# A change to a kernel

A Trainium2 kernel in raw Bass. Each change is traced through the code before it is run; then its result is given, and at the end why.

## The inputs

From the reference program:

~~~python
D_MODEL = 1024
BATCH = 1
SEQ = 256
DEPTH = 1
MIX_WIDTH = D_MODEL
SGU_GROUPS = 4
SGU_CH = D_MODEL // 8
SGU_WIDTH = SGU_GROUPS * SGU_CH
CHUNK = 128
DIFF_HEADS = 4
DIFF_QK_DIM = D_MODEL // 16
DIFF_V_DIM = 2 * DIFF_QK_DIM
DIFF_QK_WIDTH = DIFF_HEADS * 2 * DIFF_QK_DIM
DIFF_WIDTH = DIFF_HEADS * DIFF_V_DIM
Q_BLOCK = 128
IN_WIDTH = 2 * SGU_WIDTH + 2 * DIFF_QK_WIDTH + DIFF_WIDTH
MEM_LEN = 256
MEM_HEADS = 4
MEM_HEAD_DIM = D_MODEL // MEM_HEADS
MEM_WIDTH = MEM_HEADS * MEM_HEAD_DIM
N_GROUPS = 4
EXPERTS_PER_GROUP = 8
N_EXPERTS = N_GROUPS * EXPERTS_PER_GROUP
TOP_K = 2
D_EXPERT = D_MODEL // 2
EXPERT_BLOCK = 128
RMS_EPS = 1e-6
LN_EPS = 1e-5
N_MIXERS = 2
ATT_HEADS = 8
ATT_HEAD_DIM = D_MODEL // ATT_HEADS
MOBA_BLOCK = 256
MOBA_TOPK = 3
MOBA_QUERY_CHUNK = 32
MLSTM_HEADS = 8
MLSTM_DV = D_MODEL // MLSTM_HEADS
MLSTM_DQK = MLSTM_DV // 2
MLSTM_CHUNK = 64
GATE_SOFTCAP = 15.0
D_FF = 4 * D_MODEL
N_ATTN_LAYERS = (DEPTH + N_MIXERS - 1) // N_MIXERS
def setup_inputs(seed=0):
    out = dict(first_inputs(seed))
    for name, value in second_inputs(seed + 1).items():
        if name != "x":
            out[name + "_2"] = value
    return out
def setup_inputs(seed=0):
    import zlib
    import numpy as np
    out = dict(_drawn_inputs(seed))
    spreads = {}
    factors = {'sgu_ln_b': 3.914,
     'lambda_k1': 4.558,
     'lambda_q2': 4.616,
     'norm_xq': 2.844,
     'norm_mem': 3.618,
     'b_router_group': 50.016,
     'b_router_expert': 30.916,
     'norm_ffn': 3.055}
    for name, (base, spread) in spreads.items():
        noise = np.random.default_rng([zlib.crc32(name.encode()), seed]).standard_normal(out[name].shape)
        drawn = base * np.exp(spread * noise) if base else spread * noise
        out[name] = __import__('jax').numpy.asarray(drawn.astype(out[name].dtype))
    for name, factor in factors.items():
        out[name] = (out[name] * factor).astype(out[name].dtype)
    return out
~~~

## The kernel

This version passes the check below. Parts that the changes do not touch are left out, as marked.

~~~python
import math
import concourse.bass as bass
from concourse import mybir
F32 = mybir.dt.float32
I32 = mybir.dt.int32
F32R = mybir.dt.float32r
BF16 = mybir.dt.bfloat16
ALU = mybir.AluOpType
ACT = mybir.ActivationFunctionType
AX = mybir.AxisListType.X
P = 128
PIECE = 4096
UNIT = PIECE // 2
RING = 9
SLOTS = 64
TILE = 8192
TRIO = 3
# ... lines 18 to 21 left out
class Count:
    def __init__(self, nc, name, order):
        self.sem = nc.alloc_semaphore(name)
        self.value = {}
        self.made = 0
        for key in order:
            self.value[key] = len(self.value) + 1
    def at(self, key):
        return self.sem, self.value[key]
    def inc(self, key):
        self.made += 1
        assert self.value[key] == self.made, key
        return self.sem, 1
class Chain:
    def __init__(self, nc, name):
        self.sem = nc.alloc_semaphore(name)
        self.made = 0
    def inc(self):
        self.made += 1
        return self.sem, 1
    def last(self):
        return self.sem, self.made
class Banks:
    def __init__(self, nc, plan, prefix):
        turn, kept, self.bank = list(range(8)), {}, {}
        uses = [[] for _ in range(8)]
        for word in plan.split():
# ... lines 49 to 53 left out
            name, _, forced = word.lstrip("+").partition("@")
# ... lines 55 to 64 left out
    def inc(self, name):
        return self.free[self.bank[name]].sem, 1
    def before(self, name):
        sem, value = self.freed(name)
        return (sem, value - 1) if value > 1 else None
class Loads:
    def __init__(self, nc):
        self.nc, self.sems = nc, {}
    def inc(self, name):
        if name not in self.sems:
            self.sems[name] = self.nc.alloc_semaphore("load_" + name)
        return self.sems[name], 16
    def after(self, name, n):
        return self.inc(name)[0], 16 * n
class Handoffs:
    AHEAD = 3
    def __init__(self, nc, prefix):
        names = ("onehot", "route", "piece", "xT_even", "xT_odd", "turned", "routeT", "gate_up", "silu", "hidden",
                 "hidden_turned", "hiddenT", "down", "slot_weight", "y_high", "y", "scattered")
        self.sems = {name: nc.alloc_semaphore(prefix + name) for name in names}
        for name in names:
            nc.gpsimd.sem_inc(self.sems[name], self.AHEAD)
    def at(self, name, experts):
        return self.sems[name], experts + self.AHEAD
    def inc(self, name):
        return self.sems[name], 1
# ... lines 91 to 115 left out
def build_program(nc, a, out):
    _, S, D = a["x"].shape
    NH = S // P
    KC = D // P
# ... lines 120 to 124 left out
    MHD = D // MH
    NG = a["b_router_group"].shape[1]
    NE = a["b_router_expert"].shape[1]
    EPG = NE // NG
    DE = a["w_down"].shape[2] * P // D
    H2 = 8
    DH2 = D // H2
    DFF = a["w_up_2"].shape[2]
    LAMBDA_INIT = 0.8 - 0.6 * math.exp(-0.3 * 0)
    assert (S, D, M, CHUNK, DE, KC, NH) == (256, 1024, 256, 128, 512, 8, 2)
    HALF = KC // 2
    JT = P // SLOTS
    NR = NG + NE
    ROOT_D = float(D) ** -0.5
    assert ROOT_D == 2.0 ** -5
    PE, DVE, SC, POOL, SP = nc.tensor, nc.vector, nc.scalar, nc.gpsimd, nc.sync
    at = -(-nc.sbuf_base // 32) * 32
    ring = nc.alloc_sbuf_tensor("ring", [P, RING * PIECE], F32)
    arena = [nc.alloc_sbuf_tensor(f"arena{i}", [P, 2048], F32) for i in range(7)]
    arena_at = at + RING * PIECE * 4
    def rounded(name, n, offset):
        return nc.alloc_sbuf_tensor_at(name, [P, n], F32R, offset=offset)
    def arena_piece(name, offset):
# ... lines 148 to 154 stand in the diff
    iota = nc.alloc_sbuf_tensor("iota", [P, P], F32)
    gains = nc.alloc_sbuf_tensor("gains", [P, 6, KC], F32)
    small = nc.alloc_sbuf_tensor("small", [P, 128], F32)
# ... lines 158 to 163 stand in the diff
    def chunks(t):
        return t[:, :].rearrange("p (c t) -> p c t", t=S)
    X, XN, XT = tok(arena[0]), tok(arena[1]), chunks(arena[2])
    LOW0, LOW1 = slot_at(5), slot_at(5) + TILE
    def pieces(*slots):
        return [ring[:, o:o + UNIT] for s_ in slots for o in (s_ * PIECE, s_ * PIECE + UNIT)]
    def weight_parts(name, offset):
        return [[rounded(f"{name}_{part}{i}", UNIT, offset + (2 * i + k) * TILE)
                 for k, part in enumerate(("high", "low"))] for i in range(2)]
    LANE_SLOTS = (7, 0, 1, 6)
    lanes1, parts1 = pieces(*LANE_SLOTS), weight_parts("w1", slot_at(3))
    parts1.append([rounded("w1_high2", UNIT, arena_at + 4 * TILE), rounded("w1_low2", UNIT, LOW1)])
    lanes2, parts2 = pieces(3, 4, 5, 6), weight_parts("w2", slot_at(0))
    parts2.append([rounded(f"w2_{part}2", UNIT, slot_at(7) + k * TILE) for k, part in enumerate(("high", "low"))])
    def columns(w, i):
        return w.rearrange("(c p) n -> p c n", p=P)[:, :, 256 * i:256 * (i + 1)]
    def half_rows(w, j, i):
        return w.rearrange("(c p) n -> p c n", p=P)[:, HALF * i:HALF * (i + 1), 512 * j:512 * (j + 1)]
    def row_pair(w, i):
        return w.rearrange("(c p) n -> p c n", p=P)[:, 2 * i:2 * i + 2, :]
    w_z, w_kv, w_out = a["w_in"][0], a["w_kv_mem"][0], a["w_out"][0]
    w_q, w_om = a["w_q_mem"][0], a["w_o_mem"][0]
    first = {
# ... lines 187 to 197 left out
    second = {
# ... lines 199 to 204 left out
    for i in range(NF):
        second[f"f{i}"] = columns(w_up2, i)
    for i in range(NF):
        second[f"y{i}"] = row_pair(w_down2, i)
    order1, order2 = list(first), list(second)
    w_gate, w_up = a["w_gate"], a["w_up"]
    def buffers(order, alone):
        of, before, held, turn = {}, {}, {}, 0
        for u in order:
            b = 2 if u in alone else turn % 2
            turn += u not in alone
            of[u], before[u], held[b] = b, alone.get(u, held.get(b)), u
        return of, before
    buffer1, buffer2 = buffers(order1, {"om3": "qm3"}), buffers(order2, {"o3": None})
    w_down = a["w_down"]
    loads = Loads(nc)
    lane1_sem = [nc.alloc_semaphore(f"first_lane{i}") for i in range(len(lanes1))]
    lane2_sem = [nc.alloc_semaphore(f"second_lane{i}") for i in range(len(lanes2))]
    slot_sem = [nc.alloc_semaphore(f"expert_slot{i}") for i in range(RING)]
# ... lines 224 to 229 left out
    high2 = Count(nc, "second_high", order2)
    split2 = Count(nc, "second_split", order2)
    unit2 = Count(nc, "second_multiplied", order2)
    closed2 = Count(nc, "second_first_bank", [f"{t}.{h}.0" for t in "oy" for h in range(2)])
    early2 = Count(nc, "second_tokens0", [u for u in order2 if u[0] in "voy"])
# ... lines 235 to 259 left out
    vgain = Count(nc, "v_gained", ("m0", 0, "m1", 1))
# ... lines 261 to 289 left out
    hT = [chunks(rounded("hT_high", 2048, arena_at + 2 * TILE)), chunks(rounded("hT_low", 2048, LOW0))]
    memT = [chunks(rounded(f"memT_{part}", 2048, slot_at(8) + i * TILE)) for i, part in enumerate(("high", "low"))]
    mixedT = [chunks(rounded("mixed_high", 2048, arena_at + 6 * TILE)), chunks(rounded("mixed_low", 2048, LOW1))]
    xqT = [chunks(rounded("xqT_high", 2048, arena_at + 4 * TILE)), chunks(rounded("xqT_low", 2048, LOW1))]
    omT = [chunks(rounded("omT_high", 2048, arena_at + 2 * TILE)), chunks(rounded("omT_low", 2048, LOW0))]
# ... lines 295 to 301 left out
    memX, kmT = tok(ring[:, 2 * PIECE:2 * PIECE + UNIT]), chunks(arena[3])
# ... lines 303 to 325 left out
    wr = R[:, 0:KC * NR].rearrange("p (c n) -> p c n", c=KC)
# ... lines 327 to 339 left out
    rows_high_low = [tok(rounded("rows_high", 2048, arena_at + TILE)), tok(rounded("rows_low", 2048, arena_at + 6 * TILE))]
    def half_words(name, at_, n):
        return nc.alloc_sbuf_tensor_at(name, [P, n], BF16, offset=arena_at + 3 * TILE + 4 * at_)[:, :]
# ... lines 343 to 350 left out
        PE.matmul(o, lh, rh, start=start, stop=False, skip_group_check=True)
        PE.matmul(o, lh, rl, start=False, stop=False, skip_group_check=True)
        return PE.matmul(o, ll, rh, start=False, stop=stop, skip_group_check=True)
    def features(u, plan, split, unit, parts, buffer, x, ready=()):
        PE.wait_ge(*split.at(u))
        w = [t[:, :].rearrange("p (c n) -> p c n", c=KC) for t in parts[buffer[0][u]]]
        bank = open_bank(plan, u)
        order = [(n, k) for n in range(2) for k in range(KC)]
        if ready:
            order.sort(key=lambda nk: nk[1] // HALF)
        for n, k in order:
# ... lines 362 to 364 left out
            last = three(bank[:, n * S:(n + 1) * S], [t[:, k, n * P:(n + 1) * P] for t in w],
                         [t[:, k, :] for t in x], (n, k) == (0, 0) if ready else k == 0, k == KC - 1)
        last.then_inc(*unit.inc(u))
    def rows(u, plan, split, unit, early, parts, buffer, x, into, first_row, n_rows, closing, ready=None,
# ... lines 369 to 371 left out
        w = [t[:, :].rearrange("p (c n) -> p c n", c=n_rows) for t in parts[buffer[0][u]]]
        for h in halves:
            if ready:
                PE.wait_ge(*ready[h])
            for j, name in enumerate(into[h]):
# ... lines 377 to 385 left out
    def turn(plan, tag, ready, count_tag=None, src=XN, halves=(0, 1)):
        s = src.rearrange("t h (c p) -> t h c p", p=P)
# ... lines 388 to 395 left out
    def round_high(u, order, lanes, lane_sem, parts, buffer, high, unit):
        n = order.index(u)
        SC.wait_ge(lane_sem[n % len(lanes)], 16 * (n // len(lanes) + 1))
        if buffer[1][u]:
            SC.wait_ge(*unit.at(buffer[1][u]))
        SC.activation(parts[buffer[0][u]][0][:, :], lanes[n % len(lanes)], ACT.Copy).then_inc(*high.inc(u))
# ... lines 402 to 413 left out
    def square_sum(src, dump, name, s):
        SC.activation(dump, src, ACT.Square, scale=ROOT_D, accum_out=s).then_inc(*squares.inc(name))
    def scale_half(tag, h, dst, src):
        SC.wait_ge(*rstd.at(f"{tag}{h}"))
        SC.activation(dst[:, h, 512:1024], src[:, h, 512:1024], ACT.Copy, scale=stat(tag, h)).then_inc(*rows_s.inc(f"{tag}{h}"))
    def take_low(u, order, lanes, parts, buffer, high, split):
        n = order.index(u)
        DVE.wait_ge(*high.at(u))
        p = parts[buffer[0][u]]
# ... lines 423 to 434 left out
    def mean_and_scale(tag, h, dst, src):
# ... lines 436 to 439 left out
        DVE.tensor_scalar(dst[:, h, 0:512], src[:, h, 0:512], r, None, ALU.mult).then_inc(*rows_v.inc(name))
# ... lines 441 to 443 left out
    def load_first(u):
        n = order1.index(u)
        if n >= len(lanes1):
            SP.wait_ge(*split1.at(order1[n - len(lanes1)]))
        c = first[u].shape[1]
        SP.dma_start(lanes1[n % len(lanes1)].rearrange("p (c n) -> p c n", c=c),
                     first[u]).then_inc(lane1_sem[n % len(lanes1)], 16)
    def load_row(name, src):
        SP.dma_start(bc[:, :], src.partition_broadcast(P).rearrange("q l n -> q (l n)")).then_inc(*loads.inc(name))
    def first_sync():
        for h in range(NH):
            SP.dma_start(X[:, h, :], a["x"][0, h * P:(h + 1) * P, :]).then_inc(*loads.inc(f"x{h}"))
        for u in order1[0:2]:
            load_first(u)
        for h in range(NH):
            SP.dma_start(memX[:, h, :], a["mem"][0, h * P:(h + 1) * P, :]).then_inc(*loads.inc(f"mem{h}"))
        for u in order1[2:4]:
            load_first(u)
        SP.dma_start(sgu_raw, a["sgu_w"][0].rearrange("g t s -> t g s")).then_inc(*loads.inc("sgu"))
        for half, name in enumerate(("sgu_ln_g", "sgu_ln_b")):
            SP.dma_start(bc[:, 512 * half:512 * (half + 1)],
                         a[name].rearrange("l g c -> l (g c)").partition_broadcast(P)
                         .rearrange("q l n -> q (l n)")).then_inc(*loads.inc("sgu"))
        SP.dma_start(sgu_bias, a["sgu_b"].rearrange("l g c -> l (g c)")).then_inc(*loads.inc("sgu"))
        for i, name in enumerate(("lambda_q1", "lambda_k1", "lambda_q2", "lambda_k2")):
            SP.dma_start(lam_rows[:, i, :],
                         a[name].partition_broadcast(P).rearrange("q l n -> q (l n)")).then_inc(*loads.inc("lambda"))
        SP.dma_start(subln, a["diff_subln"].rearrange("l (p o) -> p (l o)", o=1)).then_inc(*loads.inc("lambda"))
        for i in (G_MEM, G_XQ, G_FFN, G_PRE2, G_FFN2):
# ... lines 473 to 480 stand in the diff
        for n in range(2):
            w = (6 + 3 * n) % RING
            for i, src in enumerate((w_gate, w_up, w_down)):
                if src is not w_down:
                    SP.wait_ge(*split1.at(last_in[w + i]))
                elif n == 0:
                    SP.wait_ge(*unit1.at("vm1.1"))
                else:
                    SP.wait_ge(*turned.at("memT11"))
                SP.dma_start(ring[:, (w + i) * PIECE:(w + i + 1) * PIECE], src[n]).then_inc(slot_sem[w + i], 16)
        SP.wait_ge(*unit1.at("om3"))
    def first_gpsimd():
# ... lines 493 to 503 left out
        POOL.iota(iota[:, :].rearrange("p (j s) -> p j s", j=JT), pattern=[[0, JT], [1, SLOTS]], base=1,
# ... lines 505 to 510 left out
        for n in range(NH):
# ... lines 512 to 514 left out
            POOL.tensor_tensor(v[:, n, :], v[:, n, :], bc[:, 0:512], ALU.mult).then_inc(*vgain.inc(f"m{n}"))
            POOL.wait_ge(*vgain.at(f"m{n}"))
            POOL.tensor_tensor(v[:, n, :], v[:, n, :], bc[:, 512:1024], ALU.add).then_inc(*vgain.inc(n))
# ... lines 518 to 533 left out
    def first_tensor():
        def f(u, x, ready=()):
            features(u, bank1, split1, unit1, parts1, buffer1, x, ready)
        def r(u, x, into, first_row, n_rows, closing, ready=None, halves=(0, 1)):
            rows(u, bank1, split1, unit1, early1, parts1, buffer1, x, into, first_row, n_rows, closing, ready, halves)
# ... lines 539 to 548 left out
        def diff_scores(u):
# ... lines 550 to 554 left out
            for i, name in enumerate((f"s{u}a", f"s{u}b")):
# ... lines 556 to 578 left out
        def gating():
            PE.wait_ge(*vgain.at(1))
# ... lines 581 to 602 left out
        def logits_turned(h):
# ... lines 604 to 606 left out
            for k in range(KC):
                last = PE.matmul(bank[0:NR, 0:P], wr[:, k, :], XT[:, k, h * P:(h + 1) * P], start=k == 0,
                                 stop=k == KC - 1)
# ... lines 610 to 639 left out
        for half in range(2):
            u = f"v.{half}"
            rows(u, bank1, split1, unit1, early1, parts1, buffer1, hT, [["v.0"], ["v.1"]], 4 * half, 4, half == 1,
# ... lines 643 to 645 left out
        turn(bank1, "memT", [(rows_v.at(f"mem{h}"), rows_s.at(f"mem{h}")) for h in range(NH)], src=memX)
# ... lines 647 to 725 left out
        turn(bank1, "fT", x2, src=X, halves=(0,))
# ... lines 727 to 729 left out
        turn(bank1, "fT", x2, src=X, halves=(1,))
# ... lines 731 to 747 left out
    def first_scalar():
        def high(u):
            round_high(u, order1, lanes1, lane1_sem, parts1, buffer1, high1, unit1)
        def rows_high(u):
            n = order1.index(u)
            SC.wait_ge(lane1_sem[n], 16)
            for c in range(4):
                o = slice(512 * c, 512 * (c + 1))
                done = row_high.inc(f"{u}{c}") if c < 3 else high1.inc(u)
                SC.activation(parts1[buffer1[0][u]][0][:, o], lanes1[n][:, o], ACT.Copy).then_inc(*done)
# ... lines 758 to 920 left out
        SC.dma_start(wr, a["w_router"].rearrange("p (c n) -> p c n", c=KC)).then_inc(*loads.inc("router"))
# ... lines 922 to 953 left out
    def first_vector():
        def low(u):
            take_low(u, order1, lanes1, parts1, buffer1, high1, split1)
        def rows_lows(u):
            n, p = order1.index(u), parts1[buffer1[0][u]]
            for c in range(4):
# ... lines 960 to 962 left out
                DVE.tensor_tensor(p[1][:, o], lanes1[n][:, o], p[0][:, o].bitcast(F32), ALU.subtract).then_inc(*done)
        def diff_soft_a(u):
# ... lines 965 to 973 left out
            for i, name in enumerate((f"s{u}a", f"s{u}b")):
# ... lines 975 to 1185 left out
    def choose_experts():
        def wide(ap, n):
            return ap.to_broadcast([P, NH, n])
        def first_max_a(hot, top_, src, n):
            DVE.wait_ge(*own_v.last())
            DVE.tensor_reduce(top_, src, AX, ALU.max).then_inc(*own_v.inc())
        def first_max_b(hot, top_, src, n):
            DVE.tensor_tensor(hot, src, wide(top_, n), ALU.is_equal).then_inc(*own_v.inc())
# ... lines 1194 to 1235 left out
        DVE.scalar_tensor_tensor(out=el2, in0=hot1, scalar=-3.0e38, in1=el, op0=ALU.mult, op1=ALU.add).then_inc(*own_v.inc())
# ... lines 1237 to 1250 left out
    def find_places():
        DVE.wait_ge(*logits_mm.at("ranks"))
        place = pos[:, :, 0:NE]
        ranks = banks[bank1.bank["ranks"]]
        DVE.scalar_tensor_tensor(out=place, in0=ranks[:, 0:2 * NE].rearrange("p (h n) -> p h n", h=NH), scalar=1.0,
# ... lines 1256 to 1285 left out
    NGU = 2 * DE // JT
    NY = D // JT
    XTE = [arena[i][:, 0:KC * TRIO * SLOTS].rearrange("p (c s) -> p c s", c=KC) for i in (2, 0)]
    SILU = arena[5][:, 1280:1280 + DE // JT]
    HID = arena[5][:, 1536:1536 + DE // JT]
    HT = arena[4][:, 1536:2048]
    SP_IOTA = arena[5][:, 1792:1792 + P]
    SLOT_WEIGHT = arena[5][:, 1920:1926].rearrange("p (b o) -> p b o", o=2)
    Y = [[rounded(f"y{t}_{part}", 512, arena_at + i * TILE + 4 * o) for part, i, o in places]
         for t, places in enumerate(((("high", 5, 0), ("low", 3, 0)), (("high", 0, 1536), ("low", 2, 1536))))]
    HOT = NH * TRIO * SLOTS
    ONEHOT = [rounded(f"onehot{i}", HOT, arena_at + 5 * TILE + 4 * (512 + i * HOT))[:, :]
# ... lines 1298 to 1300 left out
    ROUTET = rounded("routeT", 6 * NH * P, arena_at + 4 * TILE)[:, :].rearrange("p (b o h t) -> p b o h t", b=3, o=2, h=NH)
    gain_ffn = gains[:, G_FFN, :]
    HCH = DE // JT // P
    NPIECES = KC // 2
    K4 = DE // P
    def gather(q, trio, p, buffer, bank, width=TRIO * SLOTS):
        if p == 0:
            PE.wait_ge(*q.at("onehot", trio + 1))
        for c in range(2):
            k = 2 * p + c
            for h in range(NH):
                for part in rows_high_low:
                    last = PE.matmul(bank[:, c * width:(c + 1) * width], part[:, h, k * P:(k + 1) * P],
                                     ONEHOT[buffer][:, h, 0:width], start=h == 0 and part is rows_high_low[0],
                                     stop=h == NH - 1 and part is rows_high_low[1], skip_group_check=True)
        last.then_inc(*q.inc("piece"))
    def gather_even(q, trio, p, buffer, width=TRIO * SLOTS):
        PE.wait_ge(*q.at("xT_odd", 2 * trio + p // 2))
        gather(q, trio, p, buffer, GATH, width)
    def gather_odd(q, trio, p, buffer, width=TRIO * SLOTS):
        PE.wait_ge(*q.at("xT_even", 2 * trio + p // 2 + 1))
        gather(q, trio, p, buffer, GATH, width)
    def turn_route(q, turn_, b, o, built, bank):
        PE.wait_ge(*q.at("route", built))
        PE.wait_ge(*q.at("routeT", turn_))
# ... lines 1326 to 1334 stand in the diff
                                 wgu[:, :, k, t * (DE // JT):(t + 1) * (DE // JT)], start=k == 0, stop=k == KC - 1,
                                 tile_position=(0, t * SLOTS), skip_group_check=True)
        if KC - 1 in chunks_:
            last.then_inc(*q.inc("gate_up"))
        return last
    def turn_hidden(q, n):
        PE.wait_ge(*q.at("hidden", n + 1))
        PE.wait_ge(*q.at("hiddenT", n))
# ... lines 1343 to 1352 stand in the diff
                last = PE.matmul(DN[t * SLOTS:(t + 1) * SLOTS, 0:NY], HT[:, o:o + SLOTS],
# ... lines 1354 to 1366 stand in the diff
        SC.wait_ge(*q.at("piece", NPIECES * trio + p + 1))
        SC.wait_ge(*q.at("gate_up", gate_up_read))
        for c in range(2):
            k = 2 * p + c
            last = SC.activation(XTE[buffer][:, k, 0:width], GATH[:, c * width:(c + 1) * width], ACT.Copy,
                                 scale=gain_ffn[:, k:k + 1])
        last.then_inc(*q.inc("xT_even"))
    def silu_out(q, n):
        SC.wait_ge(*q.at("gate_up", n + 1))
        SC.wait_ge(*q.at("hidden", n))
        SC.activation(SILU, GU[:, 0:DE // JT], ACT.Silu).then_inc(*q.inc("silu"))
    def hiddenT_out(q, n):
        SC.wait_ge(*q.at("hidden_turned", n + 1))
        SC.wait_ge(*q.at("down", n))
        SC.activation(HT[:, 0:HCH * P], MISC[:, 256:256 + HCH * P], ACT.Copy).then_inc(*q.inc("hiddenT"))
    def y_high_out(q, n, b, odd, turned_, scattered):
        SC.wait_ge(*q.at("down", n + 1))
        SC.wait_ge(*q.at("scattered", scattered))
        SC.wait_ge(*q.at("slot_weight", turned_))
        for i in range(JT):
            p, t = slice(i * SLOTS, (i + 1) * SLOTS), i ^ odd
            last = SC.activation(Y[t][0][p, :], DN[p, 0:NY], ACT.Copy, scale=SLOT_WEIGHT[p, b, t:t + 1])
        last.then_inc(*q.inc("y_high"))
    def build_onehots(q, e, width, buffer, places, pieces_read):
        DVE.wait_ge(*q.at("piece", pieces_read))
        wide = [P, NH, width, SLOTS]
        DVE.tensor_tensor(ONEHOT[buffer][:, :, 0:width * SLOTS].rearrange("p h (j s) -> p h j s", j=width),
                          pos[:, :, bass.ds(e, width)].unsqueeze(3).to_broadcast(wide),
                          places[:, 0:SLOTS].unsqueeze(1).unsqueeze(1).to_broadcast(wide),
                          ALU.is_equal).then_inc(*q.inc("onehot"))
    def build_route(q, e, b, turned_):
        DVE.wait_ge(*q.at("turned", turned_))
        first = iota[:, :].rearrange("p (j s) -> p j s", j=JT)
        for h in range(NH):
            blocks = ROUTE[:, b, h, :].rearrange("p (j s) -> p j s", j=3)
            DVE.tensor_scalar(blocks[:, 0::2, :], first, pos[:, h, bass.ds(e, 1)], wts[:, h, bass.ds(e, 1)],
                              ALU.is_equal, ALU.mult)
            last = DVE.tensor_scalar(blocks[:, 1, :], iota[:, 0:SLOTS], pos[:, h, bass.ds(e + 1, 1)],
                                     wts[:, h, bass.ds(e + 1, 1)], ALU.is_equal, ALU.mult)
        last.then_inc(*q.inc("route"))
    def build_lone_route(q, e, turned_):
        DVE.wait_ge(*q.at("turned", turned_))
        first = SP_IOTA.rearrange("p (j s) -> p j s", j=JT)
        for h in range(NH):
            blocks = ROUTE[:, 0, h, :].rearrange("p (j s) -> p j s", j=3)
            last = DVE.tensor_scalar(blocks[:, 0::2, :], first, pos[:, h, bass.ds(e, 1)], wts[:, h, bass.ds(e, 1)],
                                     ALU.is_equal, ALU.mult)
        last.then_inc(*q.inc("route"))
    def xT_odd_out(q, trio, p, buffer, bank, gate_up_read, width=TRIO * SLOTS):
        DVE.wait_ge(*q.at("piece", NPIECES * trio + p + 1))
        DVE.wait_ge(*q.at("gate_up", gate_up_read))
        wide = [P, 2, width]
        DVE.tensor_tensor(XTE[buffer][:, 2 * p:2 * p + 2, 0:width],
# ... lines 1420 to 1422 left out
    def routeT_out(q, turn_, b, o, scattered, bank):
        DVE.wait_ge(*q.at("turned", turn_ + 1))
        DVE.wait_ge(*q.at("scattered", scattered))
# ... lines 1426 to 1428 left out
    def hidden_out(q, n):
        DVE.wait_ge(*q.at("silu", n + 1))
        DVE.wait_ge(*q.at("hidden_turned", n))
        DVE.tensor_tensor(HID, GU[:, DE // JT:NGU], SILU, ALU.mult).then_inc(*q.inc("hidden"))
    def y_low_out(q, n, b, odd):
        DVE.wait_ge(*q.at("y_high", n + 1))
        for i in range(JT):
            p, t = slice(i * SLOTS, (i + 1) * SLOTS), i ^ odd
# ... lines 1437 to 1467 stand in the diff
            scatter(q, n, n, (b + 2) % 3, 0, False)
        turn_hidden(q, n)
        if not odd:
            scatter(q, n, n, (b + 2) % 3, 1, True)
            if p is not None:
# ... lines 1473 to 1480 stand in the diff
            xT_even_out(q, trio + 1, p, 1 - buffer, TRIO * trio)
        silu_out(q, n)
        hiddenT_out(q, n)
        y_high_out(q, n, b, odd, pair * 2 + 2, pair)
    def vector_step(n, n0, trio, pair):
        s, buffer, b, odd, p = n0 % TRIO, n0 // TRIO % 2, n0 // 2 % 3, n0 % 2, PIECES_AT.get(n0 % 6)
        if odd:
            y_low_out(q, n - 1, b, 0)
        if s == 2:
            build_onehots(q, n + 4, TRIO, buffer, iota, NPIECES * trio + NPIECES)
        if odd:
            build_route(q, n + 1, (b + 1) % 3, n - 3)
        hidden_out(q, n)
        if p is not None:
            xT_odd_out(q, trio + 1, p + 1, 1 - buffer, GATH, TRIO * trio)
# ... lines 1496 to 1539 stand in the diff
        silu_out(q, 0)
        hiddenT_out(q, 0)
        y_high_out(q, 0, 0, 0, 2, 0)
    def vector_begin():
        DVE.wait_ge(*consts.at("iota"))
        build_onehots(q, 0, TRIO, 0, iota, 0)
# ... lines 1546 to 1550 left out
        build_onehots(q, TRIO, TRIO, 1, iota, 0)
        routeT_out(q, 0, 0, 0, 0, MISC)
        hidden_out(q, 0)
        routeT_out(q, 1, 0, 1, 0, GU)
    tensor_begin()
    scalar_begin()
    vector_begin()
    ROUNDS = (NE - 2) // (2 * TRIO)
# ... lines 1559 to 1579 stand in the diff
    y_high_out(q, NE - 1, LAST % 3, 1, NE, LAST)
    round_high("v0.1", order2, lanes2, lane2_sem, parts2, buffer2, high2, unit2)
    y_low_out(q, NE - 2, LAST % 3, 0)
    hidden_out(q, NE - 1)
    take_low("v0.0", order2, lanes2, parts2, buffer2, high2, split2)
    y_low_out(q, NE - 1, LAST % 3, 1)
    def load_second(u):
        n = order2.index(u)
        if n >= len(lanes2):
            SP.wait_ge(*split2.at(order2[n - len(lanes2)]))
        c = second[u].shape[1]
        SP.dma_start(lanes2[n % len(lanes2)].rearrange("p (c n) -> p c n", c=c),
# ... lines 1592 to 1608 stand in the diff
    SPILL_GATE, SPILL_DOWN = 7, 2
# ... lines 1610 to 1616 stand in the diff
        gather_even(sq, n, 2, 0, SLOTS)
        gather_odd(sq, n, 3, 0, SLOTS)
        PE.wait_ge(*sq.at("hiddenT", n))
        turn_route(sq, 2 * n, 0, 0, n + 1, MISC)
        for part in (0, 1):
            PE.wait_ge(spill_sem[part], (n + 1) * 16)
# ... lines 1623 to 1634 stand in the diff
        for p in (0, 2):
            xT_even_out(sq, n, p, 0, n, SLOTS)
        silu_out(sq, n)
        hiddenT_out(sq, n)
        y_high_out(sq, n, 0, 0, 2 * n + 2, n)
    def spill_vector(e, n):
        build_onehots(sq, e, 1, 0, SP_IOTA, NPIECES * n)
        build_lone_route(sq, e, 2 * n)
        for p in (1, 3):
            xT_odd_out(sq, n, p, 0, GATH, n, SLOTS)
        routeT_out(sq, 2 * n, 0, 0, n, MISC)
# ... lines 1646 to 1654 stand in the diff
                DVE.wait_ge(*sq.at("route", m * NE))
            if m == 0:
                DVE.memset(ROUTE[:, 0, :, SLOTS:2 * SLOTS], 0.0).then_inc(spill_iota_sem, 1)
            DVE.tensor_scalar(SP_IOTA, iota[:, :], float(SLOTS * (m + 1)), None, ALU.add).then_inc(spill_iota_sem, 1)
            DVE.wait_ge(spill_iota_sem, m + 2)
            with nc.Fori(0, NE) as e:
                n = e + m * NE
                spill_sync(e, n)
                spill_tensor(n)
                spill_scalar(n)
# ... lines 1665 to 1670 stand in the diff
    hidden_parts = [rounded("hidden_high", 8192, arena_at + 3 * TILE), rounded("hidden_low", 8192, slot_at(7))]
    wide2, row2 = [arena_piece(f"norm_{name}2", slot_at(2) + TILE + 1024 * i) for i, name in enumerate(("wide", "row"))]
    hid = [t[:, :].rearrange("p (f t) -> p f t", t=S) for t in hidden_parts]
    q2T, k2T, v2 = chunks(arena[3]), chunks(arena[4]), tok(arena[5])
    part_sq = Count(nc, "part_squares", [f"{t}{h}{j}" for t in ("z", "a", "y") for h in range(NH) for j in range(2)])
    sq_high = Count(nc, "squared_high", range(NF))
    sq_low = Count(nc, "squared_low", range(NF))
    added = Count(nc, "added", [f"{t}{h}{j}" for t in ("a", "y") for h in range(NH) for j in range(2)])
    stored = nc.alloc_semaphore("stored")
    def second_sync():
        load_second(order2[8])
        SP.wait_ge(*rows_v.at("p1"))
        load_row("mix_post", a["norm_mix_post_2"])
        for u in order2[9:25]:
            load_second(u)
        SP.wait_ge(*added.at("a11"))
        load_row("ffn_post", a["norm_ffn_post_2"])
        for u in order2[25:]:
            load_second(u)
        for h in range(NH):
            for j in range(2):
                o = slice(512 * j, 512 * (j + 1))
                SP.wait_ge(*added.at(f"y{h}{j}"))
                SP.dma_start(out[0, h * P:(h + 1) * P, o], X[:, h, o]).then_inc(stored, 16)
        SP.wait_ge(stored, 16 * NH * 2)
# ... lines 1696 to 1706 left out
    def second_tensor():
        def f(u, x, ready=()):
            features(u, bank2, split2, unit2, parts2, buffer2, x, ready)
        def r(u, x, into, first_row, n_rows, closing, ready=None, halves=(0, 1), closed=None):
            rows(u, bank2, split2, unit2, early2, parts2, buffer2, x, into, first_row, n_rows, closing, ready, halves,
# ... lines 1712 to 1824 left out
    def second_scalar():
        def high(u):
            round_high(u, order2, lanes2, lane2_sem, parts2, buffer2, high2, unit2)
# ... lines 1828 to 1863 left out
        SC.wait_ge(*q.at("scattered", NE // 2))
# ... lines 1865 to 1949 left out
    def second_vector():
        def low(u):
            take_low(u, order2, lanes2, parts2, buffer2, high2, split2)
        def gained(tag, into, h, names):
            s = small[:, 16 + 2 * h:18 + 2 * h]
            for j in range(2):
# ... lines 1956 to 1960 left out
                DVE.tensor_tensor(into[:, h, o], banks[bank2.bank[names[j]]][:, :], bc[:, o],
                                  ALU.mult).then_inc(*bank2.inc(names[j]))
        def z_gained(b):
            o = slice(512 * (b % 2), 512 * (b % 2 + 1))
            DVE.wait_ge(*part_sq.at(f"z{b // 2}{b % 2}"))
            DVE.tensor_tensor(X[:, b // 2, o], banks[b][:, :], bc[:, o], ALU.mult).then_inc(*bank2.inc(f"z{b}"))
# ... lines 1967 to 2034 left out
        DVE.wait_ge(*q.at("scattered", NE // 2))
        DVE.wait_ge(*loads.after("norm_final", 1))
# ... lines 2037 to 2129 left out
INPUTS = ("x", "mem", "w_in", "sgu_ln_g", "sgu_ln_b", "sgu_w", "sgu_b", "lambda_q1", "lambda_k1", "lambda_q2",
          "lambda_k2", "diff_subln", "w_out", "w_q_mem", "w_kv_mem", "w_o_mem", "b_router_group", "b_router_expert",
          "norm_final", "norm_mix_post_2", "norm_ffn_post_2", "w_up_2", "w_down_2", "attn_w_qkv_2",
          "attn_w_o_2")
GAINS = ("norm_mix", "norm_xq", "norm_mem", "norm_ffn", "norm_mix_pre_2", "norm_ffn_pre_2")
def kernel(**inputs):
    import numpy as np
    import concourse.bacc as bacc
    from concourse.bass_utils import run_bass_kernel_spmd
    def by_partition(w):
        return w.reshape(-1, P, w.shape[-1]).transpose(1, 0, 2).reshape(P, -1)
    laid = {name: inputs[name] for name in INPUTS}
    for name in GAINS:
        laid[name] = by_partition(np.asarray(inputs[name])[0][:, None])
    laid["w_router"] = by_partition(np.concatenate([np.asarray(inputs["w_router_group"])[0],
# ... lines 2145 to 2151 stand in the diff
        aps[name] = nc.dram_tensor("in_" + name, arrays["in_" + name].shape, F32, kind="ExternalInput").ap()
    out = nc.dram_tensor("out_0", arrays["in_x"].shape, F32, kind="ExternalOutput").ap()
    build_program(nc, aps, out)
    return run_bass_kernel_spmd(nc, [arrays], core_ids=[0]).results[0]["out_0"]
~~~

## The check

Each version is built for the chip and then run in the instruction-level simulator with its race detector on. The run must end, and the outputs must be finite and agree with the reference within bounds. A version can fail by a data race, a semaphore race, a deadlock, NaN or inf, wrong values, a read of memory that it has not written, or a refusal by the build. The simulator fills memory that was never written with NaN and refuses most reads of bytes that still belong to an earlier tile.

## Change 1, to the kernel above

~~~diff
--- before.py
+++ after.py
@@ -148,7 +148,6 @@
         return nc.alloc_sbuf_tensor_at(name, [P, 256], F32, offset=offset)[:, :]
     def slot_at(s):
         return at + s * PIECE * 4
-    bc = nc.alloc_sbuf_tensor("gain_rows", [P, 1024], F32)
     ident = nc.alloc_sbuf_tensor("ident", [P, P], F32)
     ones = nc.alloc_sbuf_tensor("ones", [P, P], F32)
     alibi = nc.alloc_sbuf_tensor("alibi", [P, S], F32)
@@ -158,6 +157,8 @@
     pos = nc.alloc_sbuf_tensor("pos", [P, NH, NE + PAD], F32)
     wts = nc.alloc_sbuf_tensor("wts", [P, NH, NE + PAD], F32)
     spill_flag = nc.alloc_sbuf_tensor("spill_flag", [1, 1], I32)
+    extra = nc.alloc_sbuf_tensor("extra_piece", [P, PIECE], F32)
+    bc = extra[:, 0:1024]
     banks = [nc.alloc_psum_tensor(f"bank{i}", [P, 512], F32) for i in range(8)]
     def tok(t):
         return t[:, :].rearrange("p (h n) -> p h n", h=NH)
@@ -473,8 +474,6 @@
             SP.dma_start(gains[:, i, :], a[GAIN_NAMES[i]]).then_inc(*loads.inc("gains" if i != G_MEM else "gain_mem"))
         for u in order1[4:29]:
             load_first(u)
-        SP.wait_ge(*vgain.at(1))
-        load_row("norm_final", a["norm_final"].rearrange("(l n) -> l n", l=1))
         load_first(order1[29])
         last_in = {s: order1[max(n for n in range(len(order1)) if n % len(lanes1) == 2 * k + 1)]
                    for k, s in enumerate(LANE_SLOTS)}
@@ -1326,9 +1325,9 @@
         for h in range(NH):
             last = PE.transpose(bank[:, h * P:(h + 1) * P], ROUTE[:, b, h, o * SLOTS:o * SLOTS + P], ident[:, :])
         last.then_inc(*q.inc("turned"))
-    def gate_up(q, n, w, buffer, e, chunks_=range(KC)):
+    def gate_up(q, n, gate, up, buffer, e, chunks_=range(KC)):
         xs = XTE[buffer][:, :, e * SLOTS:(e + 1) * SLOTS]
-        wgu = ring[:, w * PIECE:(w + 2) * PIECE].rearrange("p (m c n) -> p m c n", m=2, c=KC)
+        wgu = ring[:, :].rearrange("p (s c n) -> p s c n", s=RING, c=KC)[:, gate:up + 1:up - gate, :, :]
         for k in chunks_:
             for t in range(JT):
                 last = PE.matmul(GU[t * SLOTS:(t + 1) * SLOTS, 0:NGU], xs[:, k, :],
@@ -1343,10 +1342,10 @@
         for i in range(HCH):
             last = PE.transpose(MISC[:, 256 + i * P:256 + (i + 1) * P], HID[:, i * P:(i + 1) * P], ident[:, :])
         last.then_inc(*q.inc("hidden_turned"))
-    def down(q, n, w, odd):
+    def down(q, n, weights, odd):
         PE.wait_ge(*q.at("hiddenT", n + 1))
         PE.wait_ge(*q.at("y", n))
-        wd = ring[:, w * PIECE:(w + 1) * PIECE].rearrange("p (c n) -> p c n", n=D)
+        wd = weights.rearrange("p (c n) -> p c n", n=D)
         for k in range(K4):
             o = (k % HCH) * P + (k // HCH) * SLOTS
             for t in range(JT):
@@ -1354,13 +1353,15 @@
                                  wd[:, k, (t ^ odd) * NY:((t ^ odd) + 1) * NY], start=k == 0, stop=k == K4 - 1,
                                  tile_position=(0, t * SLOTS), skip_group_check=True)
         last.then_inc(*q.inc("down"))
-    def scatter(q, y_made, turned_, b, h, signal):
+    def scatter(q, y_made, turned_, b, h, signal, mark=None):
         PE.wait_ge(*q.at("y", y_made))
         PE.wait_ge(*q.at("routeT", turned_))
         for t in range(JT):
             for y in Y[t]:
                 last = PE.matmul(ACC[2 * h + t][:, :], ROUTET[:, b, t, h, :], y[:, :], start=False, stop=True,
                                  skip_group_check=True)
+        if mark:
+            last.then_inc(mark, 1)
         if signal:
             last.then_inc(*q.inc("scattered"))
     def xT_even_out(q, trio, p, buffer, gate_up_read, width=TRIO * SLOTS):
@@ -1437,31 +1438,54 @@
             last = DVE.scalar_tensor_tensor(out=Y[t][1][p, :], in0=DN[p, 0:NY], scalar=SLOT_WEIGHT[p, b, t:t + 1],
                                             in1=Y[t][0][p, :].bitcast(F32), op0=ALU.mult, op1=ALU.subtract)
         last.then_inc(*q.inc("y"))
-    def expert_loads(q, e, n, w, w_dn, sems, gate_up_read=None):
-        if gate_up_read is not None:
-            SP.wait_ge(*q.at("gate_up", gate_up_read))
-        for i, src in enumerate((w_gate, w_up)):
-            SP.dma_start(ring[:, (w + i) * PIECE:(w + i + 1) * PIECE],
-                         src[bass.ds(e, 1), :, :].rearrange("o p n -> (o p) n")).then_inc(sems[i], 16)
-        SP.wait_ge(*q.at("down", n))
-        SP.dma_start(ring[:, w_dn * PIECE:(w_dn + 1) * PIECE],
-                     w_down[bass.ds(e, 1), :, :].rearrange("o p n -> (o p) n")).then_inc(sems[2], 16)
-    def slots_of(n):
-        return (6 + 3 * n) % RING
+    def load_piece(place, src, sem):
+        SP.dma_start(piece(place), src).then_inc(sem, 16)
+    def expert_of(src, e):
+        return src[bass.ds(e, 1), :, :].rearrange("o p n -> (o p) n")
+    def expert_loads(q, n, n0):
+        gate, up, dn = places_of(n0)
+        SP.wait_ge(*q.at("gate_up", n - 2))
+        if up < gate + 2:
+            load_piece(gate, expert_of(w_gate, n), place_sem[gate])
+            load_piece(up, expert_of(w_up, n), place_sem[up])
+        else:
+            load_piece(up, expert_of(w_up, n), place_sem[up])
+            load_piece(gate, expert_of(w_gate, n), place_sem[gate])
+        SP.wait_ge(*q.at("down", n - 2))
+        load_piece(dn, expert_of(w_down, n), place_sem[dn])
+    EXTRA = RING
+    def places_of(n):
+        if n < 4:
+            w = (6 + 3 * n) % RING
+            return w, w + 1, EXTRA if n == 3 else w + 2
+        w = (5 + 3 * n) % RING
+        return (1, w, 0) if w + 1 == RING else (w, w + 1, w + 2)
+    LOADS_OF = {3: 4}
+    def landed(n):
+        return [16 * sum((LOADS_OF.get(m, 1) if part < 2 else 1) for m in range(n + 1) for part, p in enumerate(places_of(m))
+                         if p == place) for place in places_of(n)]
+    def piece(place):
+        return extra[:, :] if place == EXTRA else ring[:, place * PIECE:(place + 1) * PIECE]
     q = Handoffs(nc, "moe_")
     PIECES_AT = {1: 0, 2: 2, 3: 0, 5: 2}
     def tensor_step(n, n0, i, trio, pair, more=True):
-        w, s, buffer, b, odd = slots_of(n0), n0 % TRIO, n0 // TRIO % 2, n0 // 2 % 3, n0 % 2
+        s, buffer, b, odd = n0 % TRIO, n0 // TRIO % 2, n0 // 2 % 3, n0 % 2
         p = PIECES_AT.get(n0 % 6) if more else None
+        if i is None:
+            known, later = n0, 0
+        else:
+            known, later = n0 + 2 * TRIO, i - 1
+        gate, up, dn = places_of(known)
+        value_gate, value_up, value_dn = landed(known)
         if p is not None:
             gather_even(q, trio + 1, p, 1 - buffer)
-        for part in (0, 1):
-            PE.wait_ge(slot_sem[w + part], 16 * (n0 // 3 + 1) + 32 * i + (48 if n0 % 3 == 0 and n0 else 0))
+        for place, value in ((gate, value_gate), (up, value_up)):
+            PE.wait_ge(place_sem[place], value + 32 * later)
         PE.wait_ge(*q.at("xT_even", 2 * trio + 2))
         PE.wait_ge(*q.at("xT_odd", 2 * trio + 2))
         PE.wait_ge(*q.at("hidden", n))
         PE.wait_ge(*q.at("routeT", n + 1))
-        gate_up(q, n, w, buffer, s)
+        gate_up(q, n, gate, up, buffer, s)
         if odd and p is not None:
             gather_odd(q, trio + 1, p + 1, 1 - buffer)
         if not odd:
@@ -1473,8 +1497,8 @@
                 gather_odd(q, trio + 1, p + 1, 1 - buffer)
         if more:
             turn_route(q, n + 1, (b + odd) % 3, 1 - odd, pair + odd + 1, GU)
-        PE.wait_ge(slot_sem[w + 2], 16 * (n0 // 3 + 1) + 32 * i)
-        down(q, n, w + 2, odd)
+        PE.wait_ge(place_sem[dn], value_dn + 32 * later)
+        down(q, n, piece(dn), odd)
     def scalar_step(n, n0, trio, pair):
         buffer, b, odd, p = n0 // TRIO % 2, n0 // 2 % 3, n0 % 2, PIECES_AT.get(n0 % 6)
         if p is not None:
@@ -1496,44 +1520,58 @@
         routeT_out(q, n + 1, (b + odd) % 3, 1 - odd, pair + odd - 2, GU)
         if odd:
             y_low_out(q, n, b, 1)
+    place_sem = slot_sem + [nc.alloc_semaphore("expert_extra")]
     quarters = nc.alloc_semaphore("first_expert_quarters")
-    def expert_three(w):
-        for part in range(4):
-            if part < 3:
-                SP.wait_ge(quarters, part + 1)
-            else:
-                SP.wait_ge(*q.at("gate_up", 1))
-            for i, src in enumerate((w_gate, w_up)):
+    def early_loads(n):
+        gate, up, dn = places_of(n)
+        if n == 2:
+            load_piece(gate, w_gate[n], place_sem[gate])
+            load_piece(up, w_up[n], place_sem[up])
+            load_piece(dn, w_down[n], place_sem[dn])
+        elif n == 3:
+            for part in range(4):
+                if part < 3:
+                    SP.wait_ge(quarters, part + 1)
+                else:
+                    SP.wait_ge(*q.at("gate_up", 1))
                 o = slice(part * PIECE // 4, (part + 1) * PIECE // 4)
-                SP.dma_start(ring[:, (w + i) * PIECE:(w + i + 1) * PIECE][:, o], src[3][:, o]).then_inc(slot_sem[w + i], 16)
-        SP.wait_ge(*q.at("down", 1))
-        SP.dma_start(ring[:, (w + 2) * PIECE:(w + 3) * PIECE], w_down[3]).then_inc(slot_sem[w + 2], 16)
+                SP.dma_start(piece(gate)[:, o], w_gate[n][:, o]).then_inc(place_sem[gate], 16)
+                SP.dma_start(piece(up)[:, o], w_up[n][:, o]).then_inc(place_sem[up], 16)
+            SP.wait_ge(*vgain.at(1))
+            load_piece(dn, w_down[n], place_sem[dn])
+        else:
+            first, second = ((gate, w_gate), (up, w_up)) if gate < up < gate + 2 else ((up, w_up), (gate, w_gate))
+            SP.wait_ge(*q.at("down", n - 3))
+            load_piece(first[0], first[1][n], place_sem[first[0]])
+            SP.wait_ge(*q.at("gate_up", n - 2))
+            load_piece(second[0], second[1][n], place_sem[second[0]])
+            load_piece(dn, w_down[n], place_sem[dn])
     def tensor_begin():
         for h in range(NH):
             PE.wait_ge(*rows_s.at(f"ffn{h}"))
             PE.wait_ge(*rows_low.at(h))
-        w = slots_of(0)
+        gate, up, dn = places_of(0)
         gather(q, 0, 0, 0, GATH)
         gather(q, 0, 1, 0, DN)
-        for part in (0, 1):
-            PE.wait_ge(slot_sem[w + part], 16)
+        for place in (gate, up):
+            PE.wait_ge(place_sem[place], 16)
         PE.wait_ge(*bank1.freed("ranks"))
         PE.wait_ge(*q.at("xT_even", 1))
-        gate_up(q, 0, w, 0, 0, (0, 1)).then_inc(quarters, 1)
+        gate_up(q, 0, gate, up, 0, 0, (0, 1)).then_inc(quarters, 1)
         gather(q, 0, 2, 0, GATH)
         PE.wait_ge(*q.at("xT_odd", 1))
-        gate_up(q, 0, w, 0, 0, (2, 3)).then_inc(quarters, 1)
+        gate_up(q, 0, gate, up, 0, 0, (2, 3)).then_inc(quarters, 1)
         gather(q, 0, 3, 0, DN)
         PE.wait_ge(*q.at("xT_even", 2))
-        gate_up(q, 0, w, 0, 0, (4, 5)).then_inc(quarters, 1)
+        gate_up(q, 0, gate, up, 0, 0, (4, 5)).then_inc(quarters, 1)
         turn_route(q, 0, 0, 0, 1, MISC)
         PE.wait_ge(*q.at("xT_odd", 2))
-        gate_up(q, 0, w, 0, 0, (6, 7))
+        gate_up(q, 0, gate, up, 0, 0, (6, 7))
         PE.wait_ge(*q.at("routeT", 1))
         turn_hidden(q, 0)
         turn_route(q, 1, 0, 1, 1, GU)
-        PE.wait_ge(slot_sem[w + 2], 16)
-        down(q, 0, w + 2, 0)
+        PE.wait_ge(place_sem[dn], 16)
+        down(q, 0, piece(dn), 0)
     def scalar_begin():
         for p in (0, 2):
             xT_even_out(q, 0, p, 0, 0)
@@ -1559,21 +1597,19 @@
     assert NE == 2 + 2 * TRIO * ROUNDS
     def round_of_experts(i, first):
         for j in range(2 * TRIO):
-            n2 = i * (2 * TRIO) + (2 + j)
-            w2 = slots_of(2 + j)
-            if first and n2 == 3:
-                expert_three(w2)
+            if first:
+                early_loads(2 + j) if j < 5 else expert_loads(q, 7, 7)
             else:
-                expert_loads(q, n2, n2 - 2, w2, w2 + 2, [slot_sem[w2 + s_] for s_ in range(3)], n2 - 2)
+                expert_loads(q, i * (2 * TRIO) + (2 + j), 2 * TRIO + 2 + j)
             n1, trio1, pair1 = i * (2 * TRIO) + (1 + j), i * 2 + (1 + j) // TRIO, i * TRIO + (1 + j) // 2
-            tensor_step(n1, 1 + j, i, trio1, pair1)
+            tensor_step(n1, 1 + j, None if first else i, trio1, pair1)
             scalar_step(n1, 1 + j, trio1, pair1)
             vector_step(n1, 1 + j, trio1, pair1)
     round_of_experts(0, True)
     with nc.Fori(1, ROUNDS) as i:
         round_of_experts(i, False)
     LAST = NE // 2 - 1
-    tensor_step(NE - 1, NE - 1, 0, (NE - 1) // TRIO, LAST, more=False)
+    tensor_step(NE - 1, NE - 1, None, (NE - 1) // TRIO, LAST, more=False)
     silu_out(q, NE - 1)
     hiddenT_out(q, NE - 1)
     round_high("v0.0", order2, lanes2, lane2_sem, parts2, buffer2, high2, unit2)
@@ -1592,17 +1628,18 @@
                      second[u]).then_inc(lane2_sem[n % len(lanes2)], 16)
     SP.wait_ge(*q.at("gate_up", NE - 2))
     SP.wait_ge(*q.at("down", NE - 2))
-    for u in order2[0:6]:
+    for u in order2[0:4]:
         load_second(u)
     SP.wait_ge(*q.at("gate_up", NE - 1))
+    for u in order2[4:6]:
+        load_second(u)
+    load_row("norm_final", a["norm_final"].rearrange("(l n) -> l n", l=1))
     for u in order2[6:8]:
         load_second(u)
     engines = (PE, DVE, SC, POOL, SP)
     for engine in engines:
         engine.wait_ge(*spill_known.at("flag"))
     spill = nc.values_load(spill_flag[0:1, 0:1], min_val=0, max_val=1)
-    scatter(q, NE, NE, LAST % 3, 0, False)
-    scatter(q, NE, NE, LAST % 3, 1, True)
     sq = Handoffs(nc, "spill_")
     spill_sem = [nc.alloc_semaphore(f"spill_weights{i}") for i in range(3)]
     spill_iota_sem = nc.alloc_semaphore("spill_iota")
@@ -1610,7 +1647,9 @@
     passes = S // SLOTS - 1
     def spill_sync(e, n):
         SP.wait_ge(*sq.at("down", n))
-        expert_loads(sq, e, n, SPILL_GATE, SPILL_DOWN, spill_sem)
+        for place, src, sem in ((SPILL_GATE, w_gate, spill_sem[0]), (SPILL_GATE + 1, w_up, spill_sem[1]),
+                                (SPILL_DOWN, w_down, spill_sem[2])):
+            load_piece(place, expert_of(src, e), sem)
     def spill_tensor(n):
         gather_even(sq, n, 0, 0, SLOTS)
         gather_odd(sq, n, 1, 0, SLOTS)
@@ -1623,12 +1662,12 @@
         PE.wait_ge(*sq.at("xT_even", 2 * n + 2))
         PE.wait_ge(*sq.at("xT_odd", 2 * n + 2))
         PE.wait_ge(*sq.at("hidden", n))
-        gate_up(sq, n, SPILL_GATE, 0, 0)
+        gate_up(sq, n, SPILL_GATE, SPILL_GATE + 1, 0, 0)
         turn_route(sq, 2 * n + 1, 0, 1, n + 1, MISC)
         PE.wait_ge(*sq.at("routeT", 2 * n + 2))
         turn_hidden(sq, n)
         PE.wait_ge(spill_sem[2], (n + 1) * 16)
-        down(sq, n, SPILL_DOWN, 0)
+        down(sq, n, piece(SPILL_DOWN), 0)
         scatter(sq, n + 1, 2 * n + 2, 0, 0, False)
         scatter(sq, n + 1, 2 * n + 2, 0, 1, True)
     def spill_scalar(n):
@@ -1646,9 +1685,13 @@
         routeT_out(sq, 2 * n + 1, 0, 1, n, MISC)
         hidden_out(sq, n)
         y_low_out(sq, n, 0, 0)
+    last_pair_scattered = nc.alloc_semaphore("last_pair_scattered")
+    rows_cleared = nc.alloc_semaphore("rows_cleared")
     with nc.If(spill > 0):
+        scatter(q, NE, NE, LAST % 3, 0, False)
+        scatter(q, NE, NE, LAST % 3, 1, False, last_pair_scattered)
         for engine in engines:
-            engine.wait_ge(*q.at("scattered", NE // 2))
+            engine.wait_ge(last_pair_scattered, 1)
         for m in range(passes):
             if m:
                 DVE.wait_ge(*sq.at("onehot", m * NE))
@@ -1665,6 +1708,12 @@
                 spill_vector(e, n)
         for engine in engines:
             engine.wait_ge(*sq.at("scattered", passes * NE))
+        for t in range(JT):
+            for y in Y[t]:
+                DVE.memset(y[:, :].bitcast(F32), 0.0).then_inc(rows_cleared, 1)
+        PE.wait_ge(rows_cleared, 2 * JT)
+    scatter(q, NE, NE, LAST % 3, 0, False)
+    scatter(q, NE, NE, LAST % 3, 1, True)
     bank2 = Banks(nc, SECOND_BANKS, "second_")
     xT2 = [chunks(rounded("xT_high", 2048, arena_at + 2 * TILE)), chunks(rounded("xT_low", 2048, slot_at(2)))]
     o_parts = [chunks(rounded("o_high", 2048, arena_at + 6 * TILE)), chunks(rounded("o_low", 2048, slot_at(2) + TILE))]
@@ -2145,7 +2194,7 @@
                                                     np.asarray(inputs["w_router_expert"])[0]], axis=1))
     for name in ("w_gate", "w_up", "w_down"):
         laid[name] = np.stack([by_partition(w) for w in np.asarray(inputs[name])[0]])
-    nc = bacc.Bacc("TRN2", target_bir_lowering=False, num_devices=1)
+    nc = bacc.Bacc("TRN2", target_bir_lowering=False, num_devices=1, dynamic_dma_scratch_size=2048)
     arrays, aps = {}, {}
     for name, array in laid.items():
         arrays["in_" + name] = np.ascontiguousarray(array)
~~~

### Trace

1. The hunks in order.
- `bc` becomes `extra[:, 0:1024]`; `extra` is a new [128, 4096] fp32 tensor.
- `first_sync` loses `vgain.at(1)` and the `norm_final` load.
- `gate_up` takes two places through a stepped slice; `down` takes an AP; `scatter` gains `mark`.
- New `places_of`, `landed`, `piece`, `place_sem`; `expert_loads` waits on `gate_up` n-2 and `down` n-2.
- `tensor_step` waits on `landed` values plus `32 * later`.
- `early_loads` replaces `expert_three` for expert 3 and the first round's `expert_loads` for experts 2 and 4 to 6; `tensor_begin` is renamed to places.
- Tail: second-layer loads are split 0:4 and 4:6; the `norm_final` load moves there.
- The last scatter moves behind the `If`, with a copy inside it and memsets of `Y`.
- `dynamic_dma_scratch_size=2048`.

2. SBUF per partition in bytes: ring 147456, arena 57344, extra 16384, ident, ones, iota and small 512 each, alibi 1024, gains 192, pos and wts about 600, scratch 2048: about 227100 of 229376. Growth is 12288 and the scratch shrinks by 14336, so the total falls by 2048 and fits.

3. Places (gate, up, down): n0 6,7,8; n1 0,1,2; n2 3,4,5; n3 6,7,9; n4 has w=8 and gives 1,8,0; n5 2,3,4; n6 5,6,7; n7 1,8,0; period three from n4 on. Slice for n4: `1:9:7` selects slots 1 and 8, gate first, with a step of 28672 elements, below the 32768 that the Trainium skill's "SBUF — State Buffer" gives as the failing value.

4. Does `early_loads` overwrite a slot still being read? `q.at("down", k)` means experts 0 to k-1 are finished.
- n2: slots 3 to 5 follow `SP.wait_ge(*unit1.at("om3"))`; the old waits at count 0 asked for no expert to be finished, so nothing is lost.
- n3: `extra` follows `vgain.at(1)`, the last printed first-layer read of `bc`.
- n4: `down` 1 frees slot 8; `gate_up` 2 frees 1 and 0.
- n5: slot 2 after `down` 2; slots 3, 4 after `gate_up` 3.
- n6: slot 5 after `down` 3; 6, 7 after `gate_up` 4.
Every overwrite has its wait.

5. `expert_loads`, n ≥ 7: gate and up wait for experts up to n-3, whose gate and up held the same slots; down likewise. n7: slots 1, 8 and 0 were all expert 4's, covered by counts 5. n8 follows n5 and n9 follows n6 alike.

6. Counts from `landed`. Slot 6: 16 (n0), 64 (n3 quarters), so n3 waits 80 and n6's up waits 96. Slot 7: 80, then n6's down 96. Slot 8: n4 32. Slot 9: 16. In the loop `known = n0 + 6` runs 7 to 12 for i=1, and each slot takes two loads per six experts, so `32 * later` matches. Slot 1: n1, n4, then n7 48, n10 64, n13 80 = 48 + 32. For n31, `landed(31)` is direct: 16 × 11 = 176. Each new load on a slot follows a PE count that follows the wait on the previous load, so one expert is in flight per semaphore.

7. Loop index: loads use `n0 = 8 + j`, 8 to 13, congruent modulo 3 with n = 6i+2+j; the last is 31. First round `expert_loads(q, 7, 7)` at j=5. SP waits only on experts two or more behind the one being loaded; no cycle arises.

8. Tail, slots in use: n29 2,3,4; n30 5,6,7; n31 1,8,0. `lanes2 = pieces(3, 4, 5, 6)`: lanes 0,1 are slot 3, lanes 2,3 slot 4, lanes 4,5 slot 5, lanes 6,7 slot 6. `gate_up`/`down` at 30 free n29, so `order2[0:4]` is safe; `gate_up` 31 frees 5 and 6 for `order2[4:8]`.

9. `norm_final` into `bc`: `extra` was last read by expert 3's `down`, covered by `down` 30. DVE waits on `loads.after("norm_final", 1)`. The next write, `mix_post`, waits on `rows_v.at("p1")`, unchanged; the lines that place `p1` after the `norm_final` read are left out.

10. The tail's scalar and vector writes. `parts2 = weight_parts("w2", slot_at(0))`: buffer 0 high at offset 0, low at `TILE`, that is both halves of slot 0; buffer 1 is slot 1. The first unit of `order2` gets buffer 0, the second buffer 1, and `before` is None for both. Before the change `slots_of(31)` = 99 % 9 = 0, so expert 31 had gate 0, up 1, down 2. Now its down weights sit in slot 0.

11. The tail on SC: `silu_out(q, 31)`, `hiddenT_out(q, 31)`, `round_high("v0.0", ...)`. `silu_out` waits `gate_up` 32, which freed slots 0 and 1 in the old layout. `hiddenT_out` waits `hidden_turned` 32 and `down` 31, which covers experts 0 to 30 only. `round_high` waits only for `lane_sem`, then writes `parts[buffer[0][u]][0]`.

12. Which buffer does "v0.0" take? The `second` dict is left out. The tail rounds "v0.0" then "v0.1" with `high.inc(u)`, and `Count.inc` asserts keys are made in `order2` order, so they are `order2[0]` and `order2[1]`. `alone` holds only "o3", so "v0.0" takes buffer 0: bytes 0 to 8191 of slot 0.

13. PE's `down(q, 31, piece(0), 1)` waits `hiddenT` 32, then reads `wd[:, k, ...]` for k = 0 to 3 over slot 0; k = 0, 1 are its first 8192 bytes. SC increments `hiddenT` and goes straight to the write of those bytes. `down` 32 is first waited on in `y_high_out(q, 31)`, which comes after `round_high("v0.0")`. The lane semaphore comes from a DMA issued after counts of 30, so it adds no ordering against `down` of 31. The write and the read are unordered on every schedule: a data race.

14. DVE's `take_low("v0.0")` writes the other half of slot 0 after `high.at(u)` and before `y_low_out(q, 31)`; nothing earlier on DVE waits for `down` 32, so it collides with k = 2, 3 too. "v0.1" writes slot 1 after `gate_up` 32 and is safe.

15. The spill branch. The inner scatter increments only `mark`, since `signal` is False. The memsets of `Y` follow `sq` "scattered" and PE waits for `rows_cleared` 4, so the outer scatter adds zero. With `b_router_group` scaled by 50 the branch may run; either way it is reached after step 13's accesses.

16. Weighing: space, slot reuse and semaphore values close. The fault is slot 0: `round_high("v0.0")` writes it while expert 31's `down` reads it, with no wait between. It is unordered on every schedule and precedes the spill branch; wrong values would only follow from it. The race detector should report it first.

Verdict before the run: it fails with a data race (chance of passing: 6 in 100).

### Result

The version read memory that it had not written, or went out of bounds.

~~~text
RuntimeError: Attempt to read data for sbuf tensor ring (id: 6) accessed memory that's potentially conflicting with
  - w2_high0_55 (line 146, 
~~~

## Trying a fix

Step 13 found this fault. The refused read of "ring" (id 6) is expert 31's `down` on `piece(0)`; the conflicting tensor, `w2_high0`, is buffer 0's high part. The message is cut after "line 146,". `round_high("v0.0", ...)` must follow `down` 32, which `y_high_out` already awaits.

~~~diff
--- before.py
+++ after.py
@@ -1613,6 +1613,6 @@
     silu_out(q, NE - 1)
     hiddenT_out(q, NE - 1)
+    y_high_out(q, NE - 1, LAST % 3, 1, NE, LAST)
     round_high("v0.0", order2, lanes2, lane2_sem, parts2, buffer2, high2, unit2)
-    y_high_out(q, NE - 1, LAST % 3, 1, NE, LAST)
     round_high("v0.1", order2, lanes2, lane2_sem, parts2, buffer2, high2, unit2)
     y_low_out(q, NE - 2, LAST % 3, 0)
~~~

`y_high_out` waits for `down` 32, so both halves of slot 0 are written after the read: `take_low("v0.0", ...)` waits for that `high2` count. No cycle arises, because `y_low_out(q, NE - 2, ...)` and `hidden_out(q, NE - 1)` precede `take_low` on DVE. Counts and space stay as they were. What remains is a second fault hidden behind this one, in the spill branch or the left-out second layer; the printed lines show none, so a pass is likely. Chance of passing: 84 in 100.

The patched version passed the check.

The run confirms the order fix: with `y_high_out` first, the check passes; the patched version was not run on a chip. The patch cures the fault, since SC's write now follows `down` 32 and DVE's `take_low("v0.0", ...)` follows SC's. It gives up the overlap of that rounding with expert 31's `down`. A wait for `down` 32 directly before `round_high("v0.0", ...)` would serve too.

## Why change 1 failed

The message fits this rule of the check: most reads under `ring` of bytes last written under an aliasing tensor are refused, this matmul's among them. The same lines stand in the kernel before the change. There slots 0 and 1 held expert 31's gate and up, freed by the `gate_up` 32 wait in `silu_out`.

A chip could be harmed too (not run). The Trainium skill's "Trainium Architecture — The Big Picture" says engines are ordered only through semaphores, so the matmul could read second-layer weights.

The trace in hindsight. Steps 10 to 13 reached the right bytes and lines, and the race that step 13 names is real by the code. What was wrong is the predicted report: step 16 says "The race detector should report it first", and the verdict names a data race, but the run stopped at a refused read. The printed `rounded` calls `alloc_sbuf_tensor_at(name, ...)`, so the high part is a separate tensor over `ring`, while `piece(0)` reads as `ring`. No step compared the two names.

Step 13 also omits PE's waits on `y` 31 and `place_sem[dn]`; neither orders the pair. Step 14's second fault, `take_low("v0.0")` into the upper half of slot 0, is real by the code.

To carry over. When a change moves which ring slots the last trip occupies, check every tensor placed over those slots with `alloc_sbuf_tensor_at` for an order, by a wait or a chain of waits, that puts its first write after the last read. If the unordered write uses another tensor name and can land first, the check may report a refused read rather than a race.
